# A change to a kernel

A Trainium2 kernel in Tile. Each change is traced through the code before it is run; then its result is given, and at the end why.

## The reference

~~~python
import jax, jax.numpy as jnp
from jax import lax
import numpy as np
D_MODEL = 1024
BATCH = 1
SEQ = 1024
DEPTH = 1
D_MIX = D_MODEL
D_POOL = D_MIX // 2
D_LRU = D_MIX - D_POOL
POOL_WINDOWS = (2, 4, 8, 16)
N_POOL_GROUPS = len(POOL_WINDOWS)
POOL_GROUP_WIDTH = D_POOL // N_POOL_GROUPS
LRU_HEADS = 8
LRU_BLOCK = D_LRU // LRU_HEADS
CONV_WIDTH = 4
LRU_C = 8.0
D_FF = 4 * D_MODEL
PLE_DIM = 256
RMS_EPS = 1e-6
D_IN_PROJ = D_POOL + D_LRU + D_LRU
kernel_name = "hybrid_pool_rglru_block"
def rms_norm(x, g):
    xf = x.astype(jnp.float32)
    y = xf * lax.rsqrt(jnp.mean(xf * xf, axis=-1, keepdims=True) + RMS_EPS)
    return (y * g.astype(jnp.float32)).astype(x.dtype)
def multiscale_pool_mixer(u, pool_w, pool_b, pool_scale):
    B, S, _ = u.shape
    ug = u.reshape(B, S, N_POOL_GROUPS, POOL_GROUP_WIDTH).astype(jnp.float32)
    csum = jnp.cumsum(ug, axis=1)
    t = jnp.arange(S)
    outs = []
    for g, w in enumerate(POOL_WINDOWS):
        c = csum[:, :, g]
        c_lag = jnp.pad(c, ((0, 0), (w, 0), (0, 0)))[:, :S]
        count = jnp.minimum(t + 1, w).astype(jnp.float32)
        outs.append((c - c_lag) / count[None, :, None] - ug[:, :, g])
    d = jnp.stack(outs, axis=2).astype(u.dtype)
    y = jnp.einsum('bsgc,gcd->bsgd', d, pool_w) + pool_b
    return y.reshape(B, S, D_POOL) * pool_scale
def causal_depthwise_conv(u, w, b):
    S = u.shape[1]
    upad = jnp.pad(u, ((0, 0), (CONV_WIDTH - 1, 0), (0, 0)))
    y = b
    for k in range(CONV_WIDTH):
        y = y + upad[:, k:k + S] * w[k]
    return y
def _linear_recurrence_combine(c1, c2):
    a1, b1 = c1
    a2, b2 = c2
    return a1 * a2, a2 * b1 + b2
def rg_lru(u, gate_a_w, gate_a_b, gate_x_w, gate_x_b, lru_L):
    B, S, W = u.shape
    uh = u.reshape(B, S, LRU_HEADS, LRU_BLOCK)
    r = jax.nn.sigmoid(jnp.einsum('bshi,hij->bshj', uh, gate_a_w) + gate_a_b).reshape(B, S, W)
    i = jax.nn.sigmoid(jnp.einsum('bshi,hij->bshj', uh, gate_x_w) + gate_x_b).reshape(B, S, W)
    log_a = LRU_C * r.astype(jnp.float32) * jax.nn.log_sigmoid(lru_L.astype(jnp.float32))
    a = jnp.exp(log_a)
    mult = jnp.sqrt(-jnp.expm1(2.0 * log_a))
    is_first = (jnp.arange(S) == 0)[None, :, None]
    mult = jnp.where(is_first, 1.0, mult)
    b = mult * (i * u).astype(jnp.float32)
    _, h = lax.associative_scan(_linear_recurrence_combine, (a, b), axis=1)
    return h.astype(u.dtype)
def setup_inputs(seed: int = 0) -> dict:
    key = jax.random.key(seed)
    ks = jax.random.split(key, 24)
    f32 = jnp.float32
    nrm = lambda k, shape, scale: jax.random.normal(k, shape, f32) * scale
    gain = lambda k, shape: 1.0 + 0.05 * jax.random.normal(k, shape, f32)
    L = DEPTH
    rad = jnp.sqrt(jax.random.uniform(ks[12], (L, D_LRU), f32, 0.9 ** 2, 0.999 ** 2))
    lru_L = jnp.log(rad) - jnp.log1p(-rad)
    return {
        "x": jax.random.normal(ks[0], (BATCH, SEQ, D_MODEL), f32),
        "p": jax.random.normal(ks[1], (DEPTH, BATCH, SEQ, PLE_DIM), f32),
        "norm_mix_g": gain(ks[2], (L, D_MODEL)),
        "w_in": nrm(ks[3], (L, D_MODEL, D_IN_PROJ), D_MODEL ** -0.5),
        "pool_w": nrm(ks[4], (L, N_POOL_GROUPS, POOL_GROUP_WIDTH, POOL_GROUP_WIDTH), POOL_GROUP_WIDTH ** -0.5),
        "pool_b": nrm(ks[5], (L, N_POOL_GROUPS, POOL_GROUP_WIDTH), 0.01),
        "pool_scale": gain(ks[6], (L, D_POOL)),
        "conv_w": nrm(ks[7], (L, CONV_WIDTH, D_LRU), CONV_WIDTH ** -0.5),
        "conv_b": nrm(ks[8], (L, D_LRU), 0.01),
        "gate_a_w": nrm(ks[9], (L, LRU_HEADS, LRU_BLOCK, LRU_BLOCK), LRU_BLOCK ** -0.5),
        "gate_a_b": nrm(ks[10], (L, LRU_HEADS, LRU_BLOCK), 0.01),
        "gate_x_w": nrm(ks[11], (L, LRU_HEADS, LRU_BLOCK, LRU_BLOCK), LRU_BLOCK ** -0.5),
        "gate_x_b": nrm(ks[13], (L, LRU_HEADS, LRU_BLOCK), 0.01),
        "lru_L": lru_L,
        "w_out": nrm(ks[14], (L, D_MIX, D_MODEL), D_MIX ** -0.5),
        "norm_mlp_g": gain(ks[15], (L, D_MODEL)),
        "w_up": nrm(ks[16], (L, D_MODEL, D_FF), D_MODEL ** -0.5),
        "w_down": nrm(ks[17], (L, D_FF, D_MODEL), D_FF ** -0.5),
        "norm_ple_g": gain(ks[18], (L, D_MODEL)),
        "w_ple_gate": nrm(ks[19], (L, D_MODEL, D_MODEL), D_MODEL ** -0.5),
        "b_ple_gate": nrm(ks[20], (L, D_MODEL), 0.01),
        "w_ple_proj": nrm(ks[21], (L, PLE_DIM, D_MODEL), PLE_DIM ** -0.5),
        "norm_final_g": gain(ks[22], (D_MODEL,)),
    }
def reference(x, p, norm_mix_g, w_in, pool_w, pool_b, pool_scale, conv_w, conv_b,
              gate_a_w, gate_a_b, gate_x_w, gate_x_b, lru_L, w_out, norm_mlp_g,
              w_up, w_down, norm_ple_g, w_ple_gate, b_ple_gate, w_ple_proj, norm_final_g):
    h = x
    for l in range(DEPTH):
        z = rms_norm(h, norm_mix_g[l])
        proj = z @ w_in[l]
        u_pool = proj[..., :D_POOL]
        u_lru = proj[..., D_POOL:D_POOL + D_LRU]
        u_gate = proj[..., D_POOL + D_LRU:]
        y_pool = multiscale_pool_mixer(u_pool, pool_w[l], pool_b[l], pool_scale[l])
        xb = causal_depthwise_conv(u_lru, conv_w[l], conv_b[l])
        y_lru = rg_lru(xb, gate_a_w[l], gate_a_b[l], gate_x_w[l], gate_x_b[l], lru_L[l])
        y_lru = y_lru * jax.nn.gelu(u_gate)
        h = h + jnp.concatenate([y_pool, y_lru], axis=-1) @ w_out[l]
        z = rms_norm(h, norm_mlp_g[l])
        h = h + jnp.square(jax.nn.relu(z @ w_up[l])) @ w_down[l]
        z = rms_norm(h, norm_ple_g[l])
        gate = jax.nn.sigmoid(z @ w_ple_gate[l] + b_ple_gate[l])
        h = h + gate * (p[l] @ w_ple_proj[l])
    return rms_norm(h, norm_final_g)
_drawn_inputs = setup_inputs
def setup_inputs(seed=0):
    import zlib
    import numpy as np
    out = dict(_drawn_inputs(seed))
    spreads = {}
    factors = {'pool_b': 8.0,
     'conv_b': 6.399,
     'gate_a_b': 64.0,
     'gate_x_b': 64.0,
     'norm_ple_g': 23.814,
     'b_ple_gate': 200.0}
    for name, (base, spread) in spreads.items():
        noise = np.random.default_rng([zlib.crc32(name.encode()), seed]).standard_normal(out[name].shape)
        drawn = base * np.exp(spread * noise) if base else spread * noise
        out[name] = __import__('jax').numpy.asarray(drawn.astype(out[name].dtype))
    for name, factor in factors.items():
        out[name] = (out[name] * factor).astype(out[name].dtype)
    return out
~~~

## The kernel

This version passes the check below.

~~~python
from contextlib import ExitStack
import concourse.bass as bass
import concourse.tile as tile
from concourse import mybir
from concourse._compat import with_exitstack
F32 = mybir.dt.float32
F32R = mybir.dt.float32r
AF = mybir.ActivationFunctionType
ALU = mybir.AluOpType
P = 128
S = 1024
D = 1024
DFF = 4096
HALF = 512
EPS = 1e-6
WARM = 17
LATER = ((), (0, 1), (2, 3), (4, 5), (6, 7), (), ())
LAST_POOL = (3, 6)
GROUPS = (slice(0, 512), slice(512, 768), slice(768, 1024))
NT = D // P
ORDER = ((0, 1, 2, 3, 4, 5, 6, 7), (2, 3, 4, 5, 6, 7, 0, 1), (0, 1, 4, 5, 6, 7, 2, 3))
FETCH = ((0, 1, 2, 3), (0, 1), (2, 3))
NLRU = 4
NPOOL = 4
WINDOWS = (2, 4, 8, 16)
TAPS = 4
CHUNK = 8
NCHUNK = DFF // P // CHUNK
NPAIR = DFF // P // 2
PLE = 256
COLS = {}
_n = 0
for _name, _w in (
    ("g_mix", 8), ("g_mlp", 8), ("g_ple", 8), ("g_fin", 8), ("pool_b", 4), ("pool_s", 4),
    ("conv_w", 16), ("conv_b", 4), ("ga_b", 4), ("gx_b", 4), ("lru_l", 4), ("b_ple", 8),
):
    COLS[_name] = _n
    _n += _w
NVEC = _n
@with_exitstack
def block_kernel(
    ctx: ExitStack,
    tc: tile.TileContext,
    xT: bass.AP,
    pT: bass.AP,
    vec: bass.AP,
    w_lru: bass.AP,
    w_in: bass.AP,
    pool_w: bass.AP,
    gates: bass.AP,
    w_out: bass.AP,
    w_up: bass.AP,
    w_down: bass.AP,
    w_gate: bass.AP,
    w_proj: bass.AP,
    outT: bass.AP,
):
    nc = tc.nc
    pool = ctx.enter_context(tc.tile_pool(name="pool", bufs=1))
    wp = ctx.enter_context(tc.tile_pool(name="wp", bufs=2))
    pp = ctx.enter_context(tc.tile_pool(name="pp", bufs=2, space=bass.MemoryType.PSUM))
    pd = ctx.enter_context(tc.tile_pool(name="pd", bufs=4, space=bass.MemoryType.PSUM))
    def fixed(name, dt):
        return pool.tile([P, S], dt, name=name)
    h_all = pool.tile([P, NT, S], F32, name="h")
    H = [h_all[:, i] for i in range(NT)]
    T = [fixed(f"t{i}", F32) for i in range(6)]
    A = [(fixed(f"ah{i}", F32R), fixed(f"al{i}", F32R)) for i in range(NT)]
    spaces = {}
    def space(name, n, dt):
        spaces[name] = ExitStack()
        sb = spaces[name].enter_context(tc.tile_pool(name=name, bufs=1))
        return [sb.tile([P, S], dt, name=f"{name}{i}") for i in range(n)]
    def leave(name):
        spaces.pop(name).close()
    def pairs(tiles):
        return list(zip(tiles[::2], tiles[1::2]))
    R = fixed("rstd", F32)
    HL = pool.tile([P, 4, HALF], F32R, name="hl")
    dram = ctx.enter_context(tc.tile_pool(name="act", bufs=1, space=bass.MemoryType.DRAM))
    ACT = [
        [[dram.tile([P, S], F32, name=f"act{c}_{ij}_{tp}") for tp in range(2)] for ij in range(4)]
        for c in range(NCHUNK)
    ]
    B = pairs(space("y", 12, F32R)) + pairs(space("y2", 4, F32R))
    def bank(name):
        return pd.tile([P, HALF], F32, tag="pd", name=name)
    def banks(name):
        return pp.tile([P, S], F32, tag="pp", name=name)
    HALVES = FIRST, SECOND = slice(0, HALF), slice(HALF, S)
    turn = []
    def psum(name, one=False):
        turn.append(name)
        if one or len(turn) % 2 == 1:
            return [(slice(0, S), banks(name))]
        return [(hs, bank(f"{name}_{hs.start}")) for hs in HALVES]
    def f32(ap):
        return ap.bitcast(F32)
    def col(name, i):
        c = COLS[name] + i
        return vecs[:, c : c + 1]
    def split(src, hi, lo, g=None, eng=None):
        if g is None:
            nc.scalar.activation(hi, src, AF.Copy)
            (eng or nc.vector).tensor_tensor(lo, src, f32(hi), ALU.subtract)
        else:
            nc.scalar.activation(hi, src, AF.Identity, scale=g)
            nc.vector.scalar_tensor_tensor(lo, src, g, f32(hi), ALU.mult, ALU.subtract)
    def raw_tile(name):
        return wp.tile([P, S], F32, tag="raw", name=f"{name}_raw")
    def weight_tiles(name):
        return [wp.tile([P, S], F32R, tag=f"w{x}", name=f"{name}_{x}") for x in ("hi", "lo")]
    def load_weights(src, name, width=S, eng=None):
        raw = raw_tile(name)[:, :width]
        hi, lo = (t[:, :width] for t in weight_tiles(name))
        nc.sync.dma_start(raw, src)
        split(raw, hi, lo, eng=eng)
        return hi, lo
    def split_weights(name, *srcs):
        hi, lo = weight_tiles(name)
        n = 0
        for src in srcs:
            w = src.shape[-1]
            split(src, hi[:, n : n + w], lo[:, n : n + w])
            n += w
        return [(hi[:, hs], lo[:, hs]) for hs in HALVES]
    def dv(op, to, x, y):
        nc.vector.tensor_tensor(to, x, y, op)
    def gp(op, to, x, y):
        nc.gpsimd.tensor_tensor(to, x, y, op)
    up_raw, up_spare = {}, []
    def load_up(m):
        if m >= NPAIR:
            return
        up_raw[m] = [raw_tile(f"wu{m}_{i}") for i in range(2)] if m % 2 == 0 else up_spare[:2]
        for i, hs in enumerate((slice(0, S), slice(S, 2 * S))):
            nc.sync.dma_start(up_raw[m][i], w_up[m][:, hs])
    def up_blocks(m):
        a, b = up_raw[m]
        return a, b, a[:, FIRST], a[:, SECOND], b[:, FIRST], b[:, SECOND]
    def up_step(m, step):
        name = f"wu{m}_{step}"
        if m == 0:
            if step == 0:
                load_up(0)
            a, b, a11, a12, a21, a22 = up_blocks(0)
            s1, s2 = (R[:, hs] for hs in HALVES)
            if step == 0:
                gp(ALU.add, s1, a21, a22)
                gp(ALU.subtract, s2, s1, a11)
                gp(ALU.subtract, a21, a11, a21)
                return split_weights(name, s2, a21)
            if step == 1:
                w = split_weights(name, a22, s1)
                load_up(1)
                return w
            if step == 2:
                w = split_weights(name, a)
                gp(ALU.subtract, a12, a12, s2)
                return w
            return split_weights(name, a12)
        a, b, a11, a12, a21, a22 = up_blocks(m)
        s1 = T[5][:, HALVES[m % 2]]
        if step == 0:
            w = split_weights(name, a)
            gp(ALU.add, s1, a21, a22)
            gp(ALU.subtract, a21, a11, a21)
            return w
        if step == 1:
            gp(ALU.subtract, a11, s1, a11)
            gp(ALU.subtract, a12, a12, a11)
            w = split_weights(name, a)
            load_up(m + 1)
            return w
        return split_weights(name, b if step == 2 else s1)
    W, X = {}, {}
    TYPES = ("P1", "P2", "P6", "P7", "P4", "P5", "P3")
    def load_w(c, ij):
        if c < NCHUNK:
            for qp in range(2):
                load_w_part(c, ij, qp)
    def load_w_part(c, ij, qp):
        if c < NCHUNK:
            nc.sync.dma_start(W[ij, qp], w_down[c, ij, qp])
    def load_x_part(c, ij, tp):
        if c < NCHUNK:
            nc.sync.dma_start(X[ij, tp], ACT[c][ij][tp])
    def down_step(c, kind, qp):
        name = f"wd{c}_{kind}_{qp}"
        w11, w12, w21, w22 = (W[ij, qp] for ij in range(4))
        s1 = T[4 + qp]
        if kind == "P1":
            return split_weights(name, w11)
        if kind == "P2":
            w = split_weights(name, w12)
            gp(ALU.add, s1, w21, w22)
            gp(ALU.subtract, w21, w11, w21)
            gp(ALU.subtract, w11, s1, w11)
            gp(ALU.subtract, w12, w12, w11)
            return w
        src, ij = {"P6": (w11, 0), "P7": (w21, 2), "P4": (w22, 3), "P5": (s1, None), "P3": (w12, 1)}[kind]
        w = split_weights(name, src)
        if ij is not None:
            load_w_part(c + 1, ij, qp)
        return w
    todo = [(load_weights, w_lru[k * P : (k + 1) * P, :], f"wl{k}", 3 * P) for k in range(NT)]
    todo += [(load_weights, w_in[i], f"wi{i}", S, nc.gpsimd if i < 3 else None) for i in range(9)]
    todo += [(load_weights, w_out[o], f"wo{o}") for o in range(NT)]
    todo += [(up_step, m, step) for m in range(NPAIR) for step in range(4)]
    todo += [
        (down_step, c, kind, qp) for c in range(NCHUNK) for kind in TYPES for qp in range(2)
    ]
    for g, os in enumerate(FETCH):
        todo += [
            (load_weights, w_gate[o], f"wg{g}_{o}", S, nc.gpsimd if g else None) for o in os
        ]
    todo.reverse()
    asked = []
    def ask():
        if todo:
            fn, *args = todo.pop()
            asked.append(fn(*args))
    def weights():
        ask()
        return asked.pop(0)
    def small_weights(name, raw):
        hi, lo = HL[:, 2], HL[:, 3]
        split(raw, hi, lo)
        return hi, lo
    def mm(parts, whi, wlo, zhi, zlo, first, last):
        outs = [
            (slice(hs.start + n, hs.start + min(n + HALF, w)), ps[:, n : min(n + HALF, w)])
            for hs, ps in parts
            for w in (hs.stop - hs.start,)
            for n in range(0, w, HALF)
        ]
        for w, z in ((whi, zhi), (whi, zlo), (wlo, zhi)):
            for hs, ps in outs:
                nc.tensor.matmul(
                    ps, w, z[:, hs],
                    start=first and z is zhi and w is whi,
                    stop=last and w is wlo,
                )
    def kblk(t, k):
        return t[:, k * P : (k + 1) * P]
    vecs = pool.tile([P, NVEC], F32, name="vecs")
    nc.scalar.dma_start(vecs, vec)
    ones_f = pool.tile([P, P], F32, name="ones_f")
    nc.gpsimd.memset(ones_f, 1.0)
    ones = pool.tile([P, P], F32R, name="ones")
    nc.vector.tensor_copy(ones, ones_f)
    eps = pool.tile([P, 1], F32, name="eps")
    nc.scalar.activation(eps, ones_f[:, :1], AF.Copy, scale=EPS)
    recip_t = pool.tile([P, 16], F32, name="recip_t")
    for i in range(16):
        nc.gpsimd.memset(recip_t[:, i : i + 1], float(i + 1))
    nc.vector.reciprocal(recip_t, recip_t)
    class Norm:
        def __init__(self, name, acc, tmp, eng=None):
            self.name, self.acc, self.tmp = name, acc, tmp
            self.eng = eng or nc.vector
            self.n = {}
        def add(self, t, hs=slice(0, S)):
            n = self.n.get(hs.start, 0)
            if n == 0:
                nc.scalar.activation(self.acc[:, hs], t[:, hs], AF.Square)
            else:
                sq = self.tmp[n % len(self.tmp)][:, hs]
                nc.scalar.activation(sq, t[:, hs], AF.Square)
                self.eng.tensor_tensor(self.acc[:, hs], self.acc[:, hs], sq, ALU.add)
            self.n[hs.start] = n + 1
        def sums(self, halves=HALVES):
            parts = []
            for hs in halves:
                n = hs.stop - hs.start
                j = (hs.start // HALF) % 2
                hi, lo = HL[:, 2 * j, :n], HL[:, 2 * j + 1, :n]
                o = bank(f"{self.name}_ps{hs.start}")[:, :n]
                nc.vector.tensor_copy(hi, self.acc[:, hs])
                nc.vector.tensor_tensor(lo, self.acc[:, hs], f32(hi), ALU.subtract)
                nc.tensor.matmul(o, ones, hi, start=True, stop=False)
                nc.tensor.matmul(o, ones, lo, start=False, stop=True)
                parts.append((hs, o))
            return parts
        def sums_of(self, hs, squares):
            o = bank(f"{self.name}_ps{hs.start}")[:, : hs.stop - hs.start]
            for n, sq in enumerate(squares):
                nc.tensor.matmul(o, ones_f, sq, start=n == 0, stop=n == len(squares) - 1)
            return [(hs, o)]
        def rstd(self, out, parts=None):
            for hs, o in parts or self.sums():
                nc.scalar.activation(out[:, hs], o, AF.Sqrt, bias=eps, scale=1.0 / D)
                nc.vector.reciprocal(out[:, hs], out[:, hs])
    norm = Norm("n0", T[0], T[1:3], nc.gpsimd)
    ps_l = [psum(f"ps_l{o}") for o in range(3)]
    for _ in range(WARM):
        nc.tensor.matmul(ps_l[2][0][1][:, :P], ones, ones, start=True, stop=True)
    for k in range(NT):
        for hs in HALVES if k == 0 else (slice(0, S),):
            nc.sync.dma_start(H[k][:, hs], xT[k * P : (k + 1) * P, hs])
            split(H[k][:, hs], A[k][0][:, hs], A[k][1][:, hs], col("g_mix", k))
            if hs.start == 0:
                if k == 0:
                    ask()
                elif k == 1:
                    ask()
                whi, wlo = weights() if k else asked.pop(0)
        norm.add(H[k])
        if k == NT - 1:
            norm.rstd(R)
        for o in range(3):
            mm(ps_l[o], kblk(whi, o), kblk(wlo, o), *A[k], k == 0, k == NT - 1)
    nc.gpsimd.memset(T[5], 0.0)
    rv = T[5].rearrange("p (n a t c) -> p n a t c", n=2, a=2, t=2)
    for pair in range(2):
        for a in range(2):
            for par in range(2):
                r = slice(64 * par, 64 * par + 64)
                nc.sync.dma_start(rv[r, pair, a, :, r], gates[pair, a, par])
    sp = pool.tile([P, 8, NLRU], F32, name="sp")
    c0 = COLS["lru_l"]
    lv = vecs[:, c0 : c0 + NLRU]
    neg, e, s, s2, poly, cpos, cneg = (sp[:, i] for i in range(7))
    nc.vector.tensor_scalar_mul(neg, lv, -1.0)
    nc.vector.tensor_tensor(e, lv, neg, ALU.max)
    nc.scalar.activation(e, e, AF.Exp, scale=-1.0)
    nc.vector.tensor_scalar_add(s, e, 2.0)
    nc.vector.reciprocal(s, s)
    nc.vector.tensor_tensor(s, s, e, ALU.mult)
    nc.vector.tensor_tensor(s2, s, s, ALU.mult)
    nc.vector.memset(poly, 1.0 / 19)
    for n in range(8, -1, -1):
        nc.vector.tensor_tensor(poly, poly, s2, ALU.mult)
        nc.vector.tensor_scalar_add(poly, poly, 1.0 / (2 * n + 1))
    nc.vector.tensor_tensor(poly, poly, s, ALU.mult)
    nc.vector.tensor_scalar(neg, neg, 0.0, 8.0, ALU.max, ALU.mult)
    nc.vector.scalar_tensor_tensor(cpos, poly, 16.0, neg, ALU.mult, ALU.add)
    nc.vector.tensor_scalar_mul(cneg, cpos, -1.0)
    def project(i):
        whi, wlo = weights()
        ps = psum(f"ps_i{i}")
        for k in range(NT):
            mm(ps, kblk(whi, k), kblk(wlo, k), *A[k], k == 0, k == NT - 1)
        return ps
    def normed(dst, parts):
        for hs, ps in parts:
            nc.vector.tensor_tensor(dst[:, hs], ps, R[:, hs], ALU.mult)
    def conv(o, ps):
        u, xb = (H[6], T[4])[o % 2], H[o]
        normed(u, ps)
        nc.scalar.activation(
            xb, u, AF.Identity, bias=col("conv_b", o), scale=col("conv_w", 4 * o + TAPS - 1)
        )
        for j in range(1, TAPS):
            nc.vector.scalar_tensor_tensor(
                xb[:, j:], u[:, : S - j], col("conv_w", 4 * o + TAPS - 1 - j), xb[:, j:],
                ALU.mult, ALU.add,
            )
        split(xb, *B[4 + o])
    LSETS = ((H[4], H[5], H[6]), (H[7], T[3], T[4]))
    gate_w, mix_w = {}, {}
    def ask_gates(pair):
        gate_w[pair] = small_weights(f"gw{pair}", T[5][:, pair * HALF : (pair + 1) * HALF])
    def ask_mix():
        raw = wp.tile([P, S], F32, tag="raw", name="pw_raw")[:, :HALF]
        nc.sync.dma_start(raw, pool_w)
        mix_w[0] = small_weights("pw", raw)
    def lru_gates(pair):
        hi, lo = gate_w[pair]
        for t in range(2):
            o = 2 * pair + t
            ct, rt, _ = LSETS[t]
            for a, (dst, b) in enumerate(((rt, "ga_b"), (ct, "gx_b"))):
                ps = psum(f"ps_g{a}{o}")
                mm(ps, kblk(hi, 2 * a + t), kblk(lo, 2 * a + t), *B[4 + o], True, True)
                for hs, part in ps:
                    nc.scalar.activation(dst[:, hs], part, AF.Sigmoid, bias=col(b, o))
            nc.gpsimd.tensor_tensor(H[o], H[o], ct, ALU.mult)
    def lru_scan(pair):
        for t in range(2):
            o = 2 * pair + t
            a, r, m = LSETS[t]
            nc.scalar.activation(a, r, AF.Exp, scale=cneg[:, o : o + 1])
            nc.scalar.activation(r, r, AF.Tanh, scale=cpos[:, o : o + 1])
            nc.scalar.activation(m, a, AF.Square)
            nc.vector.scalar_tensor_tensor(m, m, 1.0, r, ALU.add, ALU.mult)
        for t in range(2):
            o = 2 * pair + t
            a, r, m = LSETS[t]
            nc.scalar.activation(m, m, AF.Sqrt)
            nc.vector.memset(m[:, 0:1], 1.0)
            nc.vector.tensor_tensor(m, m, H[o], ALU.mult)
            nc.vector.tensor_tensor_scan(H[o], a, m, 0.0, ALU.mult, ALU.add)
    def gate_out(o, ps):
        g = (T[0], T[1], T[5])[o % 3]
        normed(g, ps)
        nc.scalar.activation(g, g, AF.Gelu_apprx_tanh)
        nc.vector.tensor_tensor(g, g, H[o], ALU.mult)
        split(g, *B[4 + o])
    def pool_windows(g, ps):
        w = WINDOWS[g]
        u, *st = T[:3]
        normed(u, ps)
        cur, step, n = u, 1, 0
        while step < w:
            nxt = st[n % 2]
            nc.gpsimd.tensor_tensor(nxt[:, step:], cur[:, step:], cur[:, : S - step], ALU.add)
            nc.vector.tensor_copy(nxt[:, :step], cur[:, :step])
            cur, step, n = nxt, 2 * step, n + 1
        nc.vector.tensor_tensor(cur[:, : w - 1], cur[:, : w - 1], recip_t[:, : w - 1], ALU.mult)
        nc.vector.tensor_tensor(cur[:, : w - 1], cur[:, : w - 1], u[:, : w - 1], ALU.subtract)
        nc.vector.scalar_tensor_tensor(
            cur[:, w - 1 :], cur[:, w - 1 :], 1.0 / w, u[:, w - 1 :], ALU.mult, ALU.subtract
        )
        split(cur, *B[g])
    def pool_mix(pair):
        whi, wlo = mix_w[0]
        for t in range(2):
            g = 2 * pair + t
            ps = psum(f"ps_p{g}")
            mm(ps, kblk(whi, g), kblk(wlo, g), *B[g], True, True)
            for hs, part in ps:
                nc.vector.tensor_scalar(
                    T[5][:, hs], part, col("pool_b", g), col("pool_s", g), ALU.add, ALU.mult
                )
            split(T[5], *B[g])
    conv(0, ps_l[0])
    conv(1, ps_l[1])
    ask_gates(0)
    conv(2, ps_l[2])
    conv(3, project(0))
    pool_windows(0, project(1))
    lru_gates(0)
    ask_gates(1)
    pool_windows(1, project(2))
    lru_scan(0)
    ps = project(3)
    lru_gates(1)
    ask_mix()
    pool_windows(2, ps)
    ps = project(4)
    pool_mix(0)
    pool_windows(3, ps)
    gate_out(0, project(5))
    lru_scan(1)
    gate_out(1, project(6))
    pool_mix(1)
    gate_out(2, project(7))
    gate_out(3, project(8))
    norm = Norm("n1", T[4], T[5:])
    for o in range(NT):
        whi, wlo = weights()
        nc.sync.dma_start(H[o], xT[o * P : (o + 1) * P, :])
        ps = psum(f"ps_o{o}")
        for k in range(NT):
            mm(ps, kblk(whi, k), kblk(wlo, k), *B[k], k == 0, k == NT - 1)
        for hs, part in ps:
            nc.vector.tensor_tensor(H[o][:, hs], H[o][:, hs], part, ALU.add)
        norm.add(H[o])
        z = T[o % 2]
        nc.scalar.activation(z, H[o], AF.Identity, scale=col("g_mlp", o))
        if o % 2 == 1:
            z11, z12, z21, z22 = (T[i][:, hs] for i in range(2) for hs in HALVES)
            t2, t3, t4, t1 = (T[i][:, hs] for i in (2, 3) for hs in HALVES)
            for to, x, y in ((t1, z12, z11), (t2, z22, t1), (t3, z22, z12), (t4, z21, t2)):
                nc.vector.tensor_tensor(to, x, y, ALU.subtract)
            split(T[2], *A[o // 2])
            split(T[3], *A[4 + o // 2])
    def half(pair, i):
        return pair[0][:, HALVES[i]], pair[1][:, HALVES[i]]
    def up_operand(kind, t):
        if kind in ("P6", "P7"):
            return half(A[t], int(kind == "P7"))
        if kind in ("P4", "P5"):
            return half(A[4 + t], int(kind == "P5"))
        if kind in ("P1", "P2"):
            return half(B[t], int(kind == "P2"))
        return half(B[4 + t // 2], t % 2)
    def mlp_bank(name):
        turn.append(name)
        return banks(name)[:, :HALF] if len(turn) % 3 == 0 else bank(name)
    def product(ps, w, operand, ts=range(4)):
        (whi, wlo) = w
        for t in ts:
            zhi, zlo = operand(t)
            mm([(FIRST, ps)], kblk(whi, t), kblk(wlo, t), zhi, zlo, t == 0, t == 3)
    def add(to, x, y=None, eng=None):
        (eng or nc.vector).tensor_tensor(to, to if y is None else y, x, ALU.add)
    def up_sums(m):
        c1, c2 = T[2 * (m % 2)], T[2 * (m % 2) + 1]
        c11, c12, c21, c22 = (c[:, hs] for c in (c1, c2) for hs in HALVES)
        return c1, c2, c11, c12, c21, c22, T[4 if m else 5][:, HALVES[m % 2]]
    def finish_up(m, c1, c2):
        c, t = divmod(m, 4)
        for i, x in enumerate((c1, c2)):
            nc.vector.scalar_tensor_tensor(x, x, 0.0, R, ALU.max, ALU.mult)
            nc.scalar.activation(x, x, AF.Square)
            for j, hs in enumerate(HALVES):
                nc.sync.dma_start(ACT[c][2 * i + j][t // 2][:, HALVES[t % 2]], x[:, hs])
    def copy(to, x):
        nc.scalar.activation(to, x, AF.Copy)
    leave("y2")
    up_spare += space("wu", 4, F32)
    for o in range(0, NT, 2):
        t = o // 2
        for i in range(2):
            split(H[o + i][:, FIRST], *half(B[t], i), col("g_mlp", o + i))
    for o in range(1, NT, 2):
        t = o // 2
        split(H[o][:, SECOND], *half(B[4 + t // 2], t % 2), col("g_mlp", o))
    def up_first():
        c1, c2, c11, c12, c21, c22, s = up_sums(0)
        ps = {}
        ws = {}
        for kinds in (("P6", "P7"), ("P4", "P5")):
            for kind, w in zip(kinds, weights()):
                ws[kind] = w
                ps[kind] = mlp_bank(f"ps_{kind}_u0")
                product(ps[kind], w, lambda t, kind=kind: up_operand(kind, t), range(3))
        for kind in ("P6", "P7", "P4", "P5"):
            product(ps[kind], ws[kind], lambda t, kind=kind: up_operand(kind, t), range(3, 4))
        copy(s, ps["P6"])
        add(c22, ps["P7"], s)
        add(c21, ps["P4"], c22)
        add(c22, ps["P5"])
        add(c12, ps["P5"], s)
        norm.rstd(R)
        ws["P1"], ws["P2"] = weights()
        ws["P3"], _ = weights()
        for kind in ("P1", "P2", "P3"):
            x = ps[kind] = mlp_bank(f"ps_{kind}_u0")
            product(x, ws[kind], lambda t, kind=kind: up_operand(kind, t))
            if kind == "P1":
                copy(c11, x)
                for to in (c12, c21, c22):
                    add(to, x)
            else:
                add(c11 if kind == "P2" else c12, x)
        finish_up(0, c1, c2)
    done = []
    def up_pair(m):
        c1, c2, c11, c12, c21, c22, s = up_sums(m)
        def of(kind, w):
            ps = mlp_bank(f"ps_{kind}_u{m}")
            product(ps, w, lambda t: up_operand(kind, t))
            return ps
        wa, wb = weights()
        copy(s, of("P1", wa))
        add(c11, of("P2", wb), s)
        if done:
            finish_up(*done.pop())
        wa, wb = weights()
        copy(c12, of("P3", wb))
        add(s, of("P6", wa))
        wa, wb = weights()
        if m == NPAIR - 1:
            open_down()
        add(c22, of("P7", wa), s)
        if m == NPAIR - 1:
            prepare(0)
            prepare(1)
        add(c21, of("P4", wb), c22)
        wa, _ = weights()
        p5 = of("P5", wa)
        add(c22, p5)
        add(c12, p5)
        add(c12, s, eng=nc.gpsimd)
        done.append((m, c1, c2))
        if m == NPAIR - 1:
            finish_up(*done.pop())
    NOPS = NCHUNK * len(TYPES)
    def ring(n):
        i = n % 3 if n < NOPS - len(TYPES) else n % 2
        return A[2 * i : 2 * i + 2]
    ring_of = [(n % 3 if n < NOPS - len(TYPES) else (n - NOPS + len(TYPES)) % 2) for n in range(NOPS)]
    ready = [0]
    def open_down():
        leave("wu")
        leave("y")
        tiles = space("wd", 16, F32)
        for i in range(4):
            for j in range(2):
                W[i, j] = tiles[2 * i + j]
                X[i, j] = tiles[8 + 2 * i + j]
        for j in range(2):
            load_x_part(0, 0, j)
            load_w_part(0, 0, j)
        for j in range(2):
            load_x_part(0, 2, j)
            load_w_part(0, 1, j)
        for j in range(2):
            load_x_part(0, 1, j)
            load_x_part(0, 3, j)
        for j in range(2):
            load_w_part(0, 2, j)
            load_w_part(0, 3, j)
    def sums(tp, op=gp):
        x11, x12, x21, x22 = (X[ij, tp] for ij in range(4))
        op(ALU.subtract, x12, x22, x12)
        op(ALU.add, x11, x12, x11)
        op(ALU.subtract, x21, x21, x11)
    def sums_t1(tp):
        gp(ALU.subtract, T[2 + tp], X[3, tp], X[0, tp])
    def prepare(n):
        assert n == ready[0]
        ready[0] += 1
        c, kind = n // len(TYPES), TYPES[n % len(TYPES)]
        for tp in range(2):
            x11, x12, x21, x22 = (X[ij, tp] for ij in range(4))
            t1 = T[2 + tp]
            src, ij = {
                "P1": (x11, None), "P2": (x21, None), "P6": (x11, 0), "P7": (x12, 1),
                "P4": (x21, 2), "P5": (t1, None), "P3": (x22, 3),
            }[kind]
            split(src, *A[2 * ring_of[n] + tp])
            if kind == "P2" and c:
                sums(tp)
                sums_t1(tp)
            if ij is not None:
                load_x_part(c + 1, ij, tp)
    def prepare_ahead(n):
        while ready[0] < NOPS and ready[0] <= n + 2 and ring_of[ready[0]] not in ring_of[n : ready[0]]:
            prepare(ready[0])
    def z3(k, hs):
        pair = A[4 + k // 2] if hs.start < HALF else A[k // 2]
        n = (k % 2) * HALF + hs.start % HALF
        return [x[:, n : n + hs.stop - hs.start] for x in pair]
    def ple_in(o, hs, norm):
        split(H[o][:, hs], *z3(o, hs), col("g_ple", o))
        norm.add(H[o], hs)
    def down(n):
        c, kind = divmod(n, len(TYPES))
        kind = TYPES[kind]
        last = c == NCHUNK - 1
        def operand(t):
            return half(A[2 * ring_of[n] + t // 2], t % 2)
        for q in range(NT // 2):
            if q % 2 == 0:
                ws = weights()
            if n == 0:
                if q > 1:
                    sums(q - 2, dv)
            elif n == 1 and q == 0:
                sums_t1(0)
                sums_t1(1)
                prepare_ahead(0)
            elif q == int(not last):
                prepare_ahead(n)
            if q == 2 and n == NOPS - 1:
                open_ple()
            d1, d2 = 2 * q, 2 * q + 1
            c11, c12, c21, c22 = (H[d][:, hs] for d in (d1, d2) for hs in HALVES)
            u = T[q // 2][:, HALVES[q % 2]]
            x = mlp_bank(f"ps_{kind}_d{c}_{q}")
            product(x, ws[q % 2], operand)
            if kind == "P1":
                copy(u, x)
                add(c11, x)
            elif kind == "P2":
                add(c11, x)
                if last:
                    ple_in(d1, FIRST, norm2)
            elif kind == "P6":
                add(u, x)
                add(c12, u, eng=nc.gpsimd)
            elif kind == "P7":
                add(u, x)
                add(c21, u, eng=nc.gpsimd)
                add(c22, u, eng=nc.gpsimd)
            elif kind == "P4":
                add(c21, x)
                if last:
                    ple_in(d2, FIRST, norm2)
            elif kind == "P5":
                add(c12, x)
                add(c22, x)
            else:
                add(c12, x)
        if last and kind == "P5":
            norm2.rstd(R, norm2.sums((FIRST,)))
    def open_ple():
        leave("wd")
        B[:] = pairs(space("ple", 16, F32R))
        ple_operands()
    ple = []
    def ple_operands():
        for k, (rp, rw) in enumerate(((T[4], T[5]), (T[3], T[4]))):
            nc.sync.dma_start(rp, pT[k * P : (k + 1) * P, :])
            split(rp, *B[k])
            nc.sync.dma_start(rw, w_proj[k * P : (k + 1) * P, :])
            split(rw, *B[2 + k])
            ple.append((*B[k], *B[2 + k]))
    up_first()
    for m in range(1, NPAIR):
        up_pair(m)
    norm2 = Norm("n2", X[0, 0], [X[0, 1]])
    for n in range(NOPS):
        down(n)
    norm2 = Norm("n2b", T[0], T[1:3])
    fin = Norm("n3", T[0], T[1:3])
    rfin = T[5]
    gate_p, held, squares = {}, [], [T[0][:, GROUPS[-1]]]
    root = pool.tile([P, 1], F32, name="root")
    def ple_psum(g, hs, o):
        turn.append(o)
        if len(turn) % 2 == 1:
            ps = banks(f"ps_e{g}_{o}")
            pair = ps[:, :HALF], ps[:, HALF:]
        else:
            pair = bank(f"ps_e{g}_{o}"), bank(f"ps_j{g}_{o}")
        return [x[:, : hs.stop - hs.start] for x in pair]
    def ple_gate(g, hs, o, pg):
        if o in FETCH[g]:
            gate_p[o] = weights()
        whi, wlo = gate_p[o]
        for k in range(NT):
            zhi, zlo = z3(k, hs)
            mm([(slice(0, hs.stop - hs.start), pg)], kblk(whi, k), kblk(wlo, k), zhi, zlo, k == 0, k == NT - 1)
    def ple_proj(hs, o, pj):
        for k, (hi, lo, wh, wl) in enumerate(ple):
            mm([(hs, pj)], kblk(wh, o), kblk(wl, o), hi, lo, k == 0, k == len(ple) - 1)
    def ple_out(hs, o, pg, pj, add=True, last=False):
        t = T[3 + o % 2][:, : hs.stop - hs.start]
        hv = H[o][:, hs]
        nc.vector.tensor_tensor(t, pg, R[:, hs], ALU.mult)
        nc.scalar.activation(t, t, AF.Sigmoid, bias=col("b_ple", o))
        if last:
            nc.scalar.activation(root, t[:, :1], AF.Sqrt)
        e = T[3 + (o + last) % 2][:, : hs.stop - hs.start]
        nc.vector.tensor_tensor(e, t, pj, ALU.mult)
        nc.vector.tensor_tensor(hv, hv, e, ALU.add)
        if add:
            fin.add(H[o], hs)
    out_v = outT.rearrange("(o p) s -> p o s", p=P)
    def store(os, hs):
        nc.sync.dma_start(out_v[:, os, hs], h_all[:, os, hs])
    def finish(hs):
        fin.rstd(rfin, fin.sums((hs,)))
        for o in range(NT):
            hv = H[o][:, hs]
            nc.vector.scalar_tensor_tensor(hv, hv, col("g_fin", o), rfin[:, hs], ALU.mult, ALU.mult)
            if o % 4 == 3:
                store(slice(o - 3, o + 1), hs)
    def finish_last(hs, tiles, end, squares):
        fin.rstd(rfin, fin.sums_of(hs, squares))
        for n, o in enumerate(tiles):
            hv = H[o][:, hs]
            eng = nc.gpsimd if n in LAST_POOL else nc.vector
            eng.tensor_tensor(hv, hv, rfin[:, hs], ALU.mult)
            if n % 2 == 1:
                store(slice(o - 1, o + 1), hs)
        hv = H[end][:, hs]
        nc.vector.scalar_tensor_tensor(hv, hv, col("g_fin", end), rfin[:, hs], ALU.mult, ALU.mult)
        store(slice(end - 1, end + 1), hs)
    for g, hs in enumerate(GROUPS):
        for n, o in enumerate(ORDER[g]):
            pg, pj = ple_psum(g, hs, o)
            if g == 0 and n < 2:
                ple_gate(g, hs, o, pg)
                held.append((o, pg, pj))
                if n == 0:
                    continue
                for o, pg, pj in held:
                    ple_proj(hs, o, pj)
                for o, pg, pj in held:
                    ple_out(hs, o, pg, pj)
            else:
                ple_proj(hs, o, pj)
                ple_gate(g, hs, o, pg)
            if g == 0 and 1 <= n < 5:
                raw = wp.tile([P, S], F32, tag="raw", name=f"wg0_{n + 3}_raw")
                nc.sync.dma_start(raw, w_gate[n + 3])
                split(raw, *B[n + 3], eng=nc.gpsimd)
                gate_p[n + 3] = B[n + 3]
            end = g == len(GROUPS) - 1
            if g > 0 or n > 1:
                ple_out(hs, o, pg, pj, not end or n < 6, end and n == NT - 1)
            if g == 0 and n > 0:
                for o in LATER[n - 1]:
                    ple_in(o, SECOND, norm2)
                if n == NT - 2:
                    norm2.rstd(R, norm2.sums((SECOND,)))
            if end:
                hv = H[o][:, hs]
                if n >= 6:
                    sq = T[1 + n % 2][:, hs]
                    nc.scalar.activation(sq, hv, AF.Square)
                    squares.append(sq)
                if n < NT - 1:
                    nc.scalar.activation(hv, hv, AF.Identity, scale=col("g_fin", o))
            if g > 0 and n == 2:
                finish(GROUPS[g - 1])
    finish_last(GROUPS[-1], ORDER[-1][:-1], ORDER[-1][-1], squares)
    leave("ple")
def kernel(
    x, p, norm_mix_g, w_in, pool_w, pool_b, pool_scale, conv_w, conv_b,
    gate_a_w, gate_a_b, gate_x_w, gate_x_b, lru_L, w_out, norm_mlp_g,
    w_up, w_down, norm_ple_g, w_ple_gate, b_ple_gate, w_ple_proj, norm_final_g,
):
    import numpy as np
    import concourse.bacc as bacc
    from concourse.bass_utils import run_bass_kernel_spmd
    def c(a):
        return np.ascontiguousarray(a)
    def cols(a):
        return np.asarray(a).reshape(-1, P).T
    def tiles(w):
        w = np.asarray(w)
        return c(w.reshape(w.shape[0] // P, P, w.shape[1] // P, P).transpose(2, 1, 0, 3)).reshape(
            w.shape[1] // P, P, w.shape[0]
        )
    wi = np.asarray(w_in)[0]
    first = wi[:, 512 : 512 + 3 * P]
    rest = np.concatenate([wi[:, 512 + 3 * P : 1024], wi[:, :512], wi[:, 1024:]], axis=1)
    conv = np.asarray(conv_w)[0].reshape(TAPS, NLRU, P).transpose(2, 1, 0).reshape(P, NLRU * TAPS)
    vec = np.concatenate(
        [
            cols(norm_mix_g), cols(norm_mlp_g), cols(norm_ple_g), cols(norm_final_g), cols(pool_b),
            cols(pool_scale), conv, cols(conv_b), cols(gate_a_b), cols(gate_x_b), cols(lru_L),
            cols(b_ple_gate),
        ],
        axis=1,
    )
    gates = np.stack([np.asarray(g)[0].reshape(2, 2, 2, 64, 64) for g in (gate_a_w, gate_x_w)])
    gates = gates.transpose(1, 0, 3, 4, 2, 5)
    wu = np.asarray(w_up)[0].reshape(NT // 2, 2, P, NPAIR, 2, P).transpose(3, 2, 4, 1, 0, 5)
    wd = np.asarray(w_down)[0].reshape(NCHUNK, CHUNK // 2, 2, P, 2, 2, 2, P)
    wd = wd.transpose(0, 6, 2, 4, 3, 5, 1, 7)
    ins = {
        "xT": c(np.asarray(x)[0].T),
        "pT": c(np.asarray(p)[0, 0].T),
        "vec": c(vec),
        "w_lru": c(first),
        "w_in": tiles(rest),
        "pool_w": c(np.asarray(pool_w)[0].transpose(1, 0, 2)).reshape(P, NPOOL * P),
        "gates": c(gates),
        "w_out": tiles(np.asarray(w_out)[0]),
        "w_up": c(wu).reshape(NPAIR, P, 2 * D),
        "w_down": c(wd).reshape(NCHUNK, 4, 2, P, S),
        "w_gate": tiles(np.asarray(w_ple_gate)[0]),
        "w_proj": c(np.asarray(w_ple_proj)[0]),
    }
    nc = bacc.Bacc("TRN2", target_bir_lowering=False, num_devices=1, dynamic_dma_scratch_size=2048)
    args = [
        nc.dram_tensor(f"in_{n}", a.shape, mybir.dt.from_np(a.dtype), kind="ExternalInput").ap()
        for n, a in ins.items()
    ]
    args.append(nc.dram_tensor("outT", (D, S), F32, kind="ExternalOutput").ap())
    with tile.TileContext(nc) as tc:
        block_kernel(tc, *args)
    r = run_bass_kernel_spmd(nc, [{f"in_{n}": a for n, a in ins.items()}], core_ids=[0])
    return c(r.results[0]["outT"].T)[None]
~~~

## The check

Each version is built for the chip and then run in the instruction-level simulator with its race detector on. The run must end, and the outputs must be finite and agree with the reference within bounds. A version can fail by a data race, a semaphore race, a deadlock, NaN or inf, wrong values, a read of memory that it has not written, or a refusal by the build. The simulator fills memory that was never written with NaN and refuses most reads of bytes that still belong to an earlier tile. Tile gives a tile its slot at its first write; tiles of one tag take their slots in the order in which the code first writes them, while other ready work may be reordered; a deadlock over slots is found when the kernel is built.

## Change 1, to the kernel above

~~~diff
--- before.py
+++ after.py
@@ -67,9 +67,9 @@
     T = [fixed(f"t{i}", F32) for i in range(6)]
     A = [(fixed(f"ah{i}", F32R), fixed(f"al{i}", F32R)) for i in range(NT)]
     spaces = {}
-    def space(name, n, dt):
+    def space(name, n, dt, side="left"):
         spaces[name] = ExitStack()
-        sb = spaces[name].enter_context(tc.tile_pool(name=name, bufs=1))
+        sb = spaces[name].enter_context(tc.tile_pool(name=name, bufs=1, side=side))
         return [sb.tile([P, S], dt, name=f"{name}{i}") for i in range(n)]
     def leave(name):
         spaces.pop(name).close()
@@ -82,7 +82,7 @@
         [[dram.tile([P, S], F32, name=f"act{c}_{ij}_{tp}") for tp in range(2)] for ij in range(4)]
         for c in range(NCHUNK)
     ]
-    B = pairs(space("y", 12, F32R)) + pairs(space("y2", 4, F32R))
+    B = pairs(space("y", 12, F32R)) + pairs(space("y2", 4, F32R, "right"))
     def bank(name):
         return pd.tile([P, HALF], F32, tag="pd", name=name)
     def banks(name):
@@ -132,7 +132,7 @@
     def load_up(m):
         if m >= NPAIR:
             return
-        up_raw[m] = [raw_tile(f"wu{m}_{i}") for i in range(2)] if m % 2 == 0 else up_spare[:2]
+        up_raw[m] = [raw_tile(f"wu{m}_{i}") for i in range(2)] if m % 2 == 0 else up_spare
         for i, hs in enumerate((slice(0, S), slice(S, 2 * S))):
             nc.sync.dma_start(up_raw[m][i], w_up[m][:, hs])
     def up_blocks(m):
@@ -174,7 +174,12 @@
             return w
         return split_weights(name, b if step == 2 else s1)
     W, X = {}, {}
-    TYPES = ("P1", "P2", "P6", "P7", "P4", "P5", "P3")
+    KINDS = [
+        (c, kind)
+        for c in range(NCHUNK)
+        for kind in ("P1", "P2", *(("P6", "P7") if c else ("P7", "P6")), "P4", "P5", "P3")
+    ]
+    NOPS = len(KINDS)
     def load_w(c, ij):
         if c < NCHUNK:
             for qp in range(2):
@@ -185,6 +190,9 @@
     def load_x_part(c, ij, tp):
         if c < NCHUNK:
             nc.sync.dma_start(X[ij, tp], ACT[c][ij][tp])
+    def s2_s4(qp):
+        gp(ALU.subtract, W[0, qp], T[4 + qp], W[0, qp])
+        gp(ALU.subtract, W[1, qp], W[1, qp], W[0, qp])
     def down_step(c, kind, qp):
         name = f"wd{c}_{kind}_{qp}"
         w11, w12, w21, w22 = (W[ij, qp] for ij in range(4))
@@ -195,21 +203,21 @@
             w = split_weights(name, w12)
             gp(ALU.add, s1, w21, w22)
             gp(ALU.subtract, w21, w11, w21)
-            gp(ALU.subtract, w11, s1, w11)
-            gp(ALU.subtract, w12, w12, w11)
+            if c:
+                s2_s4(qp)
             return w
         src, ij = {"P6": (w11, 0), "P7": (w21, 2), "P4": (w22, 3), "P5": (s1, None), "P3": (w12, 1)}[kind]
         w = split_weights(name, src)
         if ij is not None:
             load_w_part(c + 1, ij, qp)
+        if (c, kind) == (0, "P7"):
+            s2_s4(qp)
         return w
     todo = [(load_weights, w_lru[k * P : (k + 1) * P, :], f"wl{k}", 3 * P) for k in range(NT)]
     todo += [(load_weights, w_in[i], f"wi{i}", S, nc.gpsimd if i < 3 else None) for i in range(9)]
     todo += [(load_weights, w_out[o], f"wo{o}") for o in range(NT)]
     todo += [(up_step, m, step) for m in range(NPAIR) for step in range(4)]
-    todo += [
-        (down_step, c, kind, qp) for c in range(NCHUNK) for kind in TYPES for qp in range(2)
-    ]
+    todo += [(down_step, c, kind, qp) for c, kind in KINDS for qp in range(2)]
     for g, os in enumerate(FETCH):
         todo += [
             (load_weights, w_gate[o], f"wg{g}_{o}", S, nc.gpsimd if g else None) for o in os
@@ -500,7 +508,7 @@
     def copy(to, x):
         nc.scalar.activation(to, x, AF.Copy)
     leave("y2")
-    up_spare += space("wu", 4, F32)
+    X[0, 0], X[0, 1], *up_spare = space("wu", 4, F32, "right")
     for o in range(0, NT, 2):
         t = o // 2
         for i in range(2):
@@ -545,6 +553,8 @@
             product(ps, w, lambda t: up_operand(kind, t))
             return ps
         wa, wb = weights()
+        if m == NPAIR - 1:
+            preload_down()
         copy(s, of("P1", wa))
         add(c11, of("P2", wb), s)
         if done:
@@ -568,43 +578,41 @@
         done.append((m, c1, c2))
         if m == NPAIR - 1:
             finish_up(*done.pop())
-    NOPS = NCHUNK * len(TYPES)
-    def ring(n):
-        i = n % 3 if n < NOPS - len(TYPES) else n % 2
-        return A[2 * i : 2 * i + 2]
-    ring_of = [(n % 3 if n < NOPS - len(TYPES) else (n - NOPS + len(TYPES)) % 2) for n in range(NOPS)]
+    LAST = NOPS - NOPS // NCHUNK
+    ring_of = [n % 3 if n < LAST else (n - LAST) % 2 for n in range(NOPS)]
     ready = [0]
+    def preload_down():
+        for qp in range(2):
+            W[0, qp] = raw_tile(f"w11_{qp}")
+            load_w_part(0, 0, qp)
+            load_x_part(0, 0, qp)
     def open_down():
-        leave("wu")
         leave("y")
-        tiles = space("wd", 16, F32)
-        for i in range(4):
+        tiles = space("wd", 12, F32)
+        for i in range(1, 4):
             for j in range(2):
-                W[i, j] = tiles[2 * i + j]
-                X[i, j] = tiles[8 + 2 * i + j]
-        for j in range(2):
-            load_x_part(0, 0, j)
-            load_w_part(0, 0, j)
+                W[i, j], X[i, j] = tiles[:2]
+                del tiles[:2]
         for j in range(2):
             load_x_part(0, 2, j)
             load_w_part(0, 1, j)
-        for j in range(2):
-            load_x_part(0, 1, j)
-            load_x_part(0, 3, j)
+        for i in (1, 3):
+            for j in range(2):
+                load_x_part(0, i, j)
         for j in range(2):
             load_w_part(0, 2, j)
             load_w_part(0, 3, j)
-    def sums(tp, op=gp):
-        x11, x12, x21, x22 = (X[ij, tp] for ij in range(4))
-        op(ALU.subtract, x12, x22, x12)
-        op(ALU.add, x11, x12, x11)
-        op(ALU.subtract, x21, x21, x11)
-    def sums_t1(tp):
+    def sum_t3(tp, op=gp):
+        op(ALU.subtract, X[1, tp], X[3, tp], X[1, tp])
+    def sum_t2_t4(tp, op=gp):
+        op(ALU.add, X[0, tp], X[1, tp], X[0, tp])
+        op(ALU.subtract, X[2, tp], X[2, tp], X[0, tp])
+    def sum_t1(tp):
         gp(ALU.subtract, T[2 + tp], X[3, tp], X[0, tp])
     def prepare(n):
         assert n == ready[0]
         ready[0] += 1
-        c, kind = n // len(TYPES), TYPES[n % len(TYPES)]
+        c, kind = KINDS[n]
         for tp in range(2):
             x11, x12, x21, x22 = (X[ij, tp] for ij in range(4))
             t1 = T[2 + tp]
@@ -614,8 +622,9 @@
             }[kind]
             split(src, *A[2 * ring_of[n] + tp])
             if kind == "P2" and c:
-                sums(tp)
-                sums_t1(tp)
+                sum_t3(tp)
+                sum_t2_t4(tp)
+                sum_t1(tp)
             if ij is not None:
                 load_x_part(c + 1, ij, tp)
     def prepare_ahead(n):
@@ -629,8 +638,7 @@
         split(H[o][:, hs], *z3(o, hs), col("g_ple", o))
         norm.add(H[o], hs)
     def down(n):
-        c, kind = divmod(n, len(TYPES))
-        kind = TYPES[kind]
+        c, kind = KINDS[n]
         last = c == NCHUNK - 1
         def operand(t):
             return half(A[2 * ring_of[n] + t // 2], t % 2)
@@ -639,11 +647,16 @@
                 ws = weights()
             if n == 0:
                 if q > 1:
-                    sums(q - 2, dv)
-            elif n == 1 and q == 0:
-                sums_t1(0)
-                sums_t1(1)
-                prepare_ahead(0)
+                    sum_t3(q - 2, dv)
+            elif n == 1:
+                if q == 0:
+                    prepare(2)
+                elif q > 1:
+                    sum_t2_t4(q - 2, dv)
+            elif n == 2 and q == 0:
+                sum_t1(0)
+                sum_t1(1)
+                prepare_ahead(2)
             elif q == int(not last):
                 prepare_ahead(n)
             if q == 2 and n == NOPS - 1:
@@ -660,9 +673,15 @@
                 add(c11, x)
                 if last:
                     ple_in(d1, FIRST, norm2)
+            elif n == 2:
+                add(c21, x)
+                add(c22, x)
             elif kind == "P6":
                 add(u, x)
                 add(c12, u, eng=nc.gpsimd)
+                if n == 3:
+                    add(c21, u, eng=nc.gpsimd)
+                    add(c22, u, eng=nc.gpsimd)
             elif kind == "P7":
                 add(u, x)
                 add(c21, u, eng=nc.gpsimd)
@@ -680,7 +699,8 @@
             norm2.rstd(R, norm2.sums((FIRST,)))
     def open_ple():
         leave("wd")
-        B[:] = pairs(space("ple", 16, F32R))
+        leave("wu")
+        B[:] = pairs(space("ple", 12, F32R)) + pairs(space("ple2", 4, F32R, "right"))
         ple_operands()
     ple = []
     def ple_operands():
@@ -792,6 +812,7 @@
                 finish(GROUPS[g - 1])
     finish_last(GROUPS[-1], ORDER[-1][:-1], ORDER[-1][-1], squares)
     leave("ple")
+    leave("ple2")
 def kernel(
     x, p, norm_mix_g, w_in, pool_w, pool_b, pool_scale, conv_w, conv_b,
     gate_a_w, gate_a_b, gate_x_w, gate_x_b, lru_L, w_out, norm_mlp_g,
~~~

### Trace

1. The hunks in order:
   - `space` gains `side`. `y2` goes to the right side, 4 tiles.
   - `load_up` uses the whole of `up_spare` on odd `m`.
   - `TYPES` becomes `KINDS`, with P7 before P6 when c = 0, and `NOPS` is its length.
   - `s2_s4` is split off: it runs in the P2 step if c > 0, else in P7's weight step. `todo` iterates `KINDS`.
   - `wu` (4 tiles, right) now gives `X[0,0]`, `X[0,1]` and two spare tiles.
   - `preload_down` gives `W[0,qp]` tag `raw` (2 slots) and loads W11 and X11 early.
   - `open_down` opens 12 tiles for i = 1..3.
   - `sums` becomes `sum_t3`, `sum_t2_t4` and `sum_t1`.
   - `down` moves these to n = 0, 1, 2, and changes the adds at n = 2 and n = 3.
   - `open_ple` and the last lines handle `wu` and `ple2`.

2. Space and sides. Before: 12 + 4 tiles of 4 KiB for y/y2, then 16 for `wd`, 16 for `ple`. Now: 12 left + 4 right in each phase, and the peak is the same 16. On the right, `y2` closes before `wu` opens and `wu` closes before `ple2` opens. On the left, `y`, `wd`, `ple` follow each other likewise. `wu` is still open when `y` closes, but it lies on the other side. No growth.

3. Who writes the spare tiles? `X[0, 0], X[0, 1], *up_spare = space(...)` rebinds a name of the enclosing function, which `load_up` reads at call time. `load_up(1)` runs inside `up_step(0,1)`. One step is always asked ahead, so `up_step(0,0)` is asked in the last `w_out` trip and `(0,1)` in the first `weights()` of `up_first`, after the rebinding. Two tiles remain, so `a, b = up_raw[m]` unpacks correctly.

4. Can tag `raw` jam its two slots? `preload_down` runs after the first `weights()` of m = 15, which asks (15,1). All steps of m = 14, the last users of the raw pair, are already issued. m = 15 uses the spare tiles. `load_up(16)` returns. The next raw tile is that of `w_gate[0]`, asked at n = 27, q = 2. The last read of `W[0,qp]` is P6 at c = 3, n = 23, whose reload is void at c+1 = 4. The slots free without a cycle.

5. Is `W[i,j]` defined before `down_step(0,P1,0)`? That step is asked by the fourth `weights()` of m = 15. `open_down()` runs just after the third. Defined. `X[0,tp]` is loaded from `ACT[0][0][tp]`, written by `finish_up` for m = 0..3. Written first.

6. Weight side at c = 0. The P1 step splits W11 and P2 splits W12. P2 then makes s1 = W21+W22 in `T[4+qp]` and w21 = W11-W21. P7 splits w21, reloads index 2 with chunk 1, then `s2_s4` computes W0 = s1-W0 and W1 = W1-W0. It reads only T[4+qp], W0 and W1, none of them index 2. P6 then splits W0. The weight operands hold the same values as before, so the reload inside the step is harmless here.

7. Accumulation at c = 0. n = 2 (P7) adds the product to c21 and c22. n = 3 (P6) makes u = P1+P6 and adds it to c12, c21 and c22. In total c21 and c22 each get P1+P6+P7, and c12 gets P1+P6, as before. Sound.

8. Activation side: the values wanted are T3 = X22-X12, T2 = X11+T3, T4 = X21-T2, T1 = X22-T2. By hand:
   - m = 15: `prepare(0)` splits X11 (ring 0), `prepare(1)` splits X21 (ring 1). `ready[0]` = 2.
   - n = 0, q = 2, 3: `sum_t3(0, dv)` and `sum_t3(1, dv)` leave T3 in `X[1,0]` and `X[1,1]`.
   - n = 1, q = 0: `prepare(2)` passes its assertion. `KINDS[2]` is (0, "P7"), so `src, ij` is `(x12, 1)`, ring 2, A[4] and A[5]. T3 is split.

   Question: does `prepare(2)` leave `X[1,tp]` intact for the sums that follow?

9. It ends with `if ij is not None: load_x_part(c + 1, ij, tp)`. With c = 0, ij = 1 this is `nc.sync.dma_start(X[1, tp], ACT[1][1][tp])`, for tp = 0 and 1. The guard `c < NCHUNK` sees 1 < 4, so both transfers are issued. ACT[1][1] was written by m = 4..7, so the bytes are finite.
   Then n = 1, q = 2 runs `sum_t2_t4(0, dv)`, whose first line is `op(ALU.add, X[0, tp], X[1, tp], X[0, tp])`. q = 3 does the same for tp = 1. In program order this read follows the DMA write, so Tile makes it wait for the load, and it reads chunk 1's X12. T3 of chunk 0 remains only as the split in A[4] and A[5].
   So `X[0,tp]` becomes X11(chunk 0) + X12(chunk 1), not X11 + X22 - X12 of chunk 0.

10. Does anything restore it? The second line, `X[2] = X[2] - X[0]`, carries the error into T4. At n = 2, q = 0 `sum_t1` carries it into T1. Then `prepare_ahead(2)` takes n = 3 (P6, ring 0) and n = 4 (P4, ring 1). P6, P4 and P5 of chunk 0 use the bad operands.
    The bilinear scheme needs T1..T4 consistent. With T2 off by a full activation difference E, the P6 error alone enters c12 as E times S2. P5's error in T1 is -E times S1. The two sum to -E·(S1-S2), that is -E·W11, which is not zero. c12, c21 and c22 are all touched, for a quarter of the MLP inner dimension, at the size of the real data.

11. Is it a race instead? The write and the read are on tiles that Tile tracks, so they are ordered; the order is simply the wrong one. In the old code `sums` finished at n = 0, before any prepare of P7. In later chunks all three sums run inside `prepare` of P2, before P7's reload. Chunk 1's X12 is not damaged, since only `X[0]` and `X[2]` are written.

12. Remaining places. `norm2` accumulates in `X[0,0]` from n = 22. `prepare(23)`, the last reader of X[0], is issued at n = 22, q = 0, ahead of the first `ple_in`. `open_ple` closes `wu` at n = 27, after the norm's sums at n = 26. `ring_of` equals the old list, LAST = 21. All close.

13. Weighing: no stop, NaN source or unordered access came up. The fault of step 9 is certain on every schedule and gives finite but wrong operands for three of chunk 0's seven products. The expected outcome is a run that ends with outputs clearly off the reference.

Verdict before the run: it gives wrong values (chance of passing: 3 in 100).

### Result

The version gave wrong values.

~~~text
output 0 (1, 1024, 1024): relative error 3.968e-01 (under 2e-2 is asked for); farthest at (0, 321, 446): 1.5998378992080688 for -1.6567189693450928
~~~

## Trying a fix

Step 9 found this: the relative error 3.968e-01 against 2e-2, farthest at (0, 321, 446), fits the early reload of `X[1, tp]` by `prepare(2)`. A repair must issue chunk 1's load after `sum_t2_t4` has read T3, keeping the postponed sums.

~~~diff
--- before.py
+++ after.py
@@ -626,5 +626,5 @@
                 sum_t2_t4(tp)
                 sum_t1(tp)
-            if ij is not None:
+            if ij is not None and n != 2:
                 load_x_part(c + 1, ij, tp)
     def prepare_ahead(n):
@@ -654,4 +654,5 @@
                 elif q > 1:
                     sum_t2_t4(q - 2, dv)
+                    load_x_part(1, 1, q - 2)
             elif n == 2 and q == 0:
                 sum_t1(0)
~~~

`sum_t2_t4` now reads chunk 0's T3, and the load that overwrites `X[1, tp]` follows in program order, so Tile holds it until that read ends. Both parts are still loaded once, long before `prepare(8)` uses chunk 1's X12. No tile or space is added. The remaining risk is a second numerical slip hidden by the first; the weight sums and the adds at n = 2 and n = 3 check out by hand. Chance of passing: 94 in 100.

The patched version passed the check.

The pass confirms the placement of the reload, and with it the other hunks as they stand together; none was tested alone, and the patched version was not run on a chip. The patch cures the fault. It keeps P7 before P6 and the postponed sums, and gives up only the head start of chunk 1's X12 load, now issued at q = 2 and 3 of n = 1.

## Why change 1 failed

The deciding rule comes from the code: a buffer may be reloaded only after the last operation in program order that needs its old contents. Before the change `sums` had finished with T3 at n = 0, ahead of any P7 preparation. Tile keeps the order written for conflicting accesses to a tile that it tracks, so no race arises. A chip would compute the same wrong values, because the program's own order asks for them (not run).

The trace in hindsight. The forecast before the first run was right, and steps 8 and 9 decided it. Step 10's algebra holds on recount: with error E in T2, c12 gets E·S2 - E·S1 = -E·W11.

The result agrees with step 11 that the outcome is wrong values and no race. The patched version alters only this reload, so its pass bears out step 9.

To carry over. When a change moves a refill of a buffer earlier, or a reader of that buffer later, list every reader of the old contents, the in-place sums included, and check that the refill is issued after the last of them in the special-cased first chunk as well as in the steady one.
